# A change to a kernel

A Trainium2 kernel in Tile for eight cores. Each change is traced through the code before it is run; then its result is given, and at the end why.

## The inputs

From the reference program:

~~~python
D_MODEL = 1024
BATCH = 1
SEQ = 1024
DEPTH = 1
GDN_HEADS = 8
GDN_DK = 128
GDN_DV = 128
CONV_K = 4
CHUNK = 64
DSA_HEADS = 8
DSA_DH = 128
KV_RANK = 256
IDX_HEADS = 8
IDX_DIM = 64
TOPK_MAX = 256
Q_BLOCK = 128
NUM_BUCKETS = 32
MAX_DISTANCE = 128
EPS = 1e-6
GDN_W = GDN_HEADS * GDN_DV
DSA_W = DSA_HEADS * DSA_DH
SPLITS = (GDN_HEADS * GDN_DK, GDN_HEADS * GDN_DK, GDN_W,
          GDN_W, GDN_HEADS, GDN_HEADS,
          DSA_W, KV_RANK, DSA_W,
          IDX_HEADS * IDX_DIM, IDX_DIM, IDX_HEADS,
          2 * D_MODEL)
PROJ_W = sum(SPLITS)
kernel_name = 'hybrid_gdn_dsa_gated_merge_block'
_drawn_inputs = setup_float32
def setup_float32(seed: int = 0) -> dict:
    key = jax.random.key(0)
    ks = jax.random.split(key, 20)
    nrm = jax.random.normal
    D = D_MODEL
    x = nrm(ks[0], (BATCH, SEQ, D), jnp.float32)
    c = nrm(ks[1], (BATCH, D), jnp.float32)
    norm_g = 1.0 + 0.02 * nrm(ks[2], (DEPTH, D), jnp.float32)
    w_ada = nrm(ks[3], (DEPTH, D, 3 * D), jnp.float32) * D ** -0.5
    b_ada = 0.01 * nrm(ks[4], (DEPTH, 3 * D), jnp.float32)
    w_in = nrm(ks[5], (DEPTH, D, PROJ_W), jnp.float32) * D ** -0.5
    conv_w = nrm(ks[6], (DEPTH, CONV_K, 2 * GDN_HEADS * GDN_DK + GDN_W), jnp.float32) * CONV_K ** -0.5
    a_log = jnp.log(jax.random.uniform(ks[7], (DEPTH, GDN_HEADS), jnp.float32, 1.0, 16.0))
    dt = jnp.exp(jax.random.uniform(ks[8], (DEPTH, GDN_HEADS), jnp.float32,
                                    math.log(1e-3), math.log(1e-1)))
    dt_bias = jnp.log(jnp.expm1(dt))
    gdn_norm_g = 1.0 + 0.02 * nrm(ks[9], (DEPTH, GDN_DV), jnp.float32)
    w_o_gdn = nrm(ks[10], (DEPTH, GDN_W, D), jnp.float32) * GDN_W ** -0.5
    kv_norm_g = 1.0 + 0.02 * nrm(ks[11], (DEPTH, KV_RANK), jnp.float32)
    w_uk = nrm(ks[12], (DEPTH, KV_RANK, DSA_HEADS, DSA_DH), jnp.float32) * KV_RANK ** -0.5
    w_uv = nrm(ks[13], (DEPTH, KV_RANK, DSA_HEADS, DSA_DH), jnp.float32) * KV_RANK ** -0.5
    w_o_dsa = nrm(ks[14], (DEPTH, DSA_W, D), jnp.float32) * DSA_W ** -0.5
    w_out = nrm(ks[15], (DEPTH, D, D), jnp.float32) * D ** -0.5
    rel_bias = 0.5 * nrm(ks[16], (NUM_BUCKETS, DSA_HEADS), jnp.float32)
    final_g = 1.0 + 0.02 * nrm(ks[17], (D,), jnp.float32)
    return {'x': x, 'c': c, 'norm_g': norm_g, 'w_ada': w_ada, 'b_ada': b_ada, 'w_in': w_in,
            'conv_w': conv_w, 'a_log': a_log, 'dt_bias': dt_bias, 'gdn_norm_g': gdn_norm_g,
            'w_o_gdn': w_o_gdn, 'kv_norm_g': kv_norm_g, 'w_uk': w_uk, 'w_uv': w_uv,
            'w_o_dsa': w_o_dsa, 'w_out': w_out, 'rel_bias': rel_bias, 'final_g': final_g}
def setup_float32(seed=0):
    import zlib
    import numpy as np
    out = dict(_drawn_inputs(seed))
    spreads = {}
    factors = {'norm_g': 5.61,
     'b_ada': 6.559,
     'gdn_norm_g': 28.98,
     'kv_norm_g': 8.0,
     'rel_bias': 3.61,
     'final_g': 7.96}
    for name, (base, spread) in spreads.items():
        noise = np.random.default_rng([zlib.crc32(name.encode()), seed]).standard_normal(out[name].shape)
        drawn = base * np.exp(spread * noise) if base else spread * noise
        out[name] = __import__('jax').numpy.asarray(drawn.astype(out[name].dtype))
    for name, factor in factors.items():
        out[name] = (out[name] * factor).astype(out[name].dtype)
    return out
def setup_inputs():
    return {k: jnp.asarray(v).astype(jnp.bfloat16) for k, v in setup_float32(0).items()}
~~~

## The kernel

This version passes the check below. Parts that the changes do not touch are left out, as marked.

~~~python
import math
import numpy as np
import concourse.bass as bass
from concourse import mybir
dt = mybir.dt
F32, BF, HF = dt.float32, dt.bfloat16, dt.float16
ALU = mybir.AluOpType
ACTF = mybir.ActivationFunctionType
AX = mybir.AxisListType
GROUPS = [list(range(8))]
NEG = -1.0e30
EPS = 1e-6
N_BISECT = 12
def input_shard_spec():
    eight = ("core_a", "core_b", "hbm")
    return {
        "w_ada": (None, None, eight),
        "b_ada": (None, eight),
        "a_log": (None, eight),
        "dt_bias": (None, eight),
    }
def _bucket(n):
    n = max(n, 0)
    if n < 16:
        return n
    v = 16 + int(np.float32(np.log(np.float32(n) / np.float32(16.0))) / np.float32(math.log(8.0)) * np.float32(16))
    return min(v, 31)
def _consts():
    i = np.arange(128)
    ident = np.eye(128, dtype=np.float32)
    tri = (i[:, None] <= i[None, :]).astype(np.float32)
    c32 = np.concatenate([ident, tri], 1)
    lv = []
    for s in (1, 2, 4, 8, 16, 32, 64):
        j, k = i[:, None], i[None, :]
        m = ((j // (2 * s) == k // (2 * s)) & ((j // s) % 2 == 0) & ((k // s) % 2 == 1)).astype(np.float32)
        lv.append(m)
    lv = np.concatenate(lv, 1).astype(np.float16)
    oh = np.zeros((8, 32, 376), np.float32)
    for c in range(8):
        for u in range(376):
            n = 128 + 8 * 15 + c - u
            if n >= 0:
                oh[c, _bucket(n), u] = 1.0
    tpos = (8 * i[:, None] + np.arange(8)[None, :]).astype(np.float32)
    sel = np.zeros((8, 16, 2), np.float16)
    for c in range(8):
        sel[c, c, 0] = 1
        sel[c, 8 + c, 1] = 1
    e48 = (np.arange(48)[:, None] % 16 == np.arange(16)[None, :]).astype(np.float16)
    return c32, lv, oh.astype(np.float16), tpos, sel, e48
def kernel(tc, ins, outs):
    nc = tc.nc
    c32_np, lv_np, oh_np, tpos_np, sel_np, e48_np = _consts()
    c32_d = nc.inline_tensor(c32_np, name="kc32")
    lv_d = nc.inline_tensor(lv_np, name="klv")
    oh_d = nc.inline_tensor(oh_np, name="koh")
    tpos_d = nc.inline_tensor(tpos_np, name="ktpos")
    sel_d = nc.inline_tensor(sel_np, name="ksel")
    e48_d = nc.inline_tensor(e48_np, name="ke48")
    x = ins["x"][0]
    w_in = ins["w_in"][0]
    wink = w_in.rearrange("(k p) n -> p k n", p=128)
    import contextlib
    es = contextlib.ExitStack()
    with es:
        const = es.enter_context(tc.sbuf_pool(name="const", bufs=1))
        wp = es.enter_context(tc.sbuf_pool(name="wp", bufs=1))
        act = es.enter_context(tc.sbuf_pool(name="act", bufs=1))
        ar = es.enter_context(tc.sbuf_pool(name="ar", bufs=1))
        wk = es.enter_context(tc.sbuf_pool(name="wk", bufs=2))
        ps = es.enter_context(tc.psum_pool(name="ps", bufs=3))
        psw = es.enter_context(tc.psum_pool(name="psw", bufs=2))
        QO, UO, CO = 30720, 38912, 45088
        def mm(tag="d"):
            return ps.tile([128, 512], F32, name="mm" + tag, tag=tag)
        def mmh(tag="d"):
            return ps.tile([128, 1024], HF, name="mmh" + tag, tag=tag)
        def half():
            return psw.tile([128, 512], F32, name="w", tag="w")
        dma = nc.sync.dma_start
        pid = nc.sync.partition_id()
        adma = nc.scalar.dma_start
        wrm = const.tile([128, 1], F32, name="wrm")
        nc.vector.memset(wrm[:], 0.0)
        nc.scalar.activation(wrm[:], wrm[:], ACTF.Silu)
        vec = const.tile([8, 128], BF, name="vec")
        dma(out=vec[:], in_=ins["c"].rearrange("o (k p) -> (o k) p", p=128))
        c32 = const.tile([128, 256], F32, name="c32")
        dma(out=c32[:], in_=c32_d[:, :])
        ident = c32[:, 0:128]
        tri = c32[:, 128:256]
        wada = wp.tile([128, 8, 384], BF, name="wada", offset=0)
        wav = ins["w_ada"][0].rearrange("(k p) n -> p k n", p=128)
        dma(out=wada[:, 0:4], in_=wav[:, 0:4])
        xo = act.tile([128, 1024], BF, name="xo")
        dma(out=xo[:], in_=x.rearrange("(l r) d -> l r d", r=8)[:, bass.ds(pid, 1), :].rearrange("l r d -> l (r d)"))
        dma(out=wada[:, 4:8], in_=wav[:, 4:8])
        vec1 = const.tile([14, 128], BF, name="vec1")
        adma(out=vec1[8:11], in_=ins["b_ada"].rearrange("o (k p) -> (o k) p", p=128))
        adma(out=vec1[0:8], in_=ins["norm_g"].rearrange("o (k p) -> (o k) p", p=128))
        adma(out=vec1[11:13], in_=ins["kv_norm_g"].rearrange("o (k p) -> (o k) p", p=128))
        adma(out=vec1[13:14], in_=ins["gdn_norm_g"][:, :])
        gate0 = []
        gateh = []
        gate1 = []
        gate2 = []
        gate3 = []
        wkv = wp.tile([128, 8, 272], BF, name="wkv", offset=6144)
        dma(out=wkv[:, :, 0:256], in_=wink[:, :, 5136:5392])
        wg = wp.tile([128, 8, 8, 128], BF, name="wg", offset=20992)
        wgv = w_in[:, 0:4096].rearrange("(k p) (g h n) -> p k g h n", p=128, g=4, h=8)
        dma(out=wg[:, :, 1], in_=wgv[:, :, 1, bass.ds(pid, 1), :].rearrange("p k h n -> p k (h n)"))
        wki = wp.tile([128, 8, 2, 64], BF, name="wki", offset=10752)
        gate0.append(dma(out=wki[:, :, 0], in_=wink[:, :, 6928:6992]))
        gate0.append(dma(out=wkv[:, :, 256:272], in_=wink[:, :, 4096:4112]))
        alog = const.tile([128, 2], BF, name="alog")
        adma(out=alog[:, 0:1], in_=ins["a_log"][:, :].broadcast_to([128, 1]))
        adma(out=alog[:, 1:2], in_=ins["dt_bias"][:, :].broadcast_to([128, 1]))
        rb = const.tile([32, 2, 8], BF, name="rb")
        adma(out=rb[:, 0], in_=ins["rel_bias"][:, :])
        adma(out=rb[:, 1], in_=ins["rel_bias"][31:32, :].broadcast_to([32, 8]))
        tpos = const.tile([128, 1], F32, name="tpos")
        dma(out=tpos[:], in_=tpos_d[:, bass.ds(pid, 1)])
        sel = const.tile([16, 2], HF, name="sel")
        dma(out=sel[:], in_=sel_d[bass.ds(pid, 1), :, :].rearrange("o p n -> (o p) n"))
        oh = const.tile([32, 376], HF, name="oh")
        dma(out=oh[:], in_=oh_d[bass.ds(pid, 1), :, :].rearrange("o p n -> (o p) n"))
        vec2 = const.tile([12, 128], BF, name="vec2")
        conv_v = ins["conv_w"][0].rearrange("j (g h n) -> j g h n", g=3, h=8)
        for j in range(4):
            dma(out=vec2[3 * j:3 * j + 3],
                in_=conv_v[j, :, bass.ds(pid, 1), :].rearrange("g h n -> (g h) n"))
        gateh.append(dma(out=wg[:, :, 0], in_=wgv[:, :, 0, bass.ds(pid, 1), :].rearrange("p k h n -> p k (h n)")))
        wqi = wp.tile([128, 8, 512], BF, name="wqi", offset=12800)
        gate1.append(dma(out=wqi[:], in_=wink[:, :, 6416:6928]))
        wwi = wp.tile([128, 8, 8], BF, name="wwi")
        dma(out=wwi[:], in_=wink[:, :, 6992:7000])
        for g in (2,):
            (gate0 if g == 0 else gate3).append(dma(out=wg[:, :, g], in_=wgv[:, :, g, bass.ds(pid, 1), :].rearrange("p k h n -> p k (h n)")))
        e48 = const.tile([48, 16], HF, name="e48")
        dma(out=e48[:], in_=e48_d[:, :])
        lv = const.tile([128, 7, 128], HF, name="lv")
        dma(out=lv[:], in_=lv_d.rearrange("p (s n) -> p s n", s=7))
        late = gate2
        late.append(dma(out=wg[:, :, 4], in_=w_in[:, 4112:5136].rearrange("(k p) (h n) -> p k h n", p=128, h=8)[:, :, bass.ds(pid, 1), :].rearrange("p k h n -> p k (h n)")))
        wuk = wp.tile([128, 2, 128], BF, name="wuk", offset=57856)
        late.append(dma(out=wuk[:], in_=ins["w_uk"][0].rearrange("(t p) h d -> p t h d", p=128)[:, :, bass.ds(pid, 1), :].rearrange("p t h d -> p t (h d)")))
        late.append(dma(out=wg[:, :, 3], in_=wgv[:, :, 3, bass.ds(pid, 1), :].rearrange("p k h n -> p k (h n)")))
        late.append(dma(out=wg[:, :, 5], in_=w_in[:, 5392:6416].rearrange("(k p) (h n) -> p k h n", p=128, h=8)[:, :, bass.ds(pid, 1), :].rearrange("p k h n -> p k (h n)")))
        glv = w_in[:, 7000:9048].rearrange("(k p) (g h n) -> p k g h n", p=128, g=2, h=8)
        for g in range(2):
            late.append(dma(out=wg[:, :, 6 + g], in_=glv[:, :, g, bass.ds(pid, 1), :].rearrange("p k h n -> p k (h n)")))
        wuv = wp.tile([128, 2, 8, 128], BF, name="wuv", offset=53760)
        late.append(dma(out=wuv[:], in_=ins["w_uv"][0].rearrange("(t p) h d -> p t h d", p=128)))
        def wsq(n, o):
            v = ins[n][0].rearrange("(k p) n -> p k n", p=128)
            t = wp.tile([128, 8, 1024], BF, name=n, offset=o)
            for j in range(4):
                late.append(dma(out=t[:, 2 * j:2 * j + 2], in_=v[:, 2 * j:2 * j + 2]))
            return t
        wod = wsq("w_o_dsa", 0)
        wog = wsq("w_o_gdn", 37376)
        fg = const.tile([128, 1024], BF, name="fg")
        late.append(dma(out=fg[:], in_=ins["final_g"].rearrange("(o n) -> o n", o=1).broadcast_to([128, 1024])))
        wout = wsq("w_out", 20992)
        def gate(dmas, on):
            for d in dmas:
                tc.add_manual_dep(d.ins, on.ins.name, mybir.DependencyInfo(mybir.DependencyClass.Sync, mybir.DependencyReason.DATA), reason="hold for the exchange")
        mhalf = const.tile([128, 16], F32, name="mhalf")
        nc.gpsimd.memset(mhalf[:], -0.5)
        identh = const.tile([128, 128], HF, name="identh")
        nc.vector.tensor_copy(identh[:], ident)
        identb = const.tile([128, 128], BF, name="identb")
        nc.vector.tensor_copy(identb[:], ident)
        negm = const.tile([128, 128], BF, name="negm")
        nc.vector.tensor_scalar(negm[:], tri, -1.0, -NEG, ALU.add, ALU.mult)
        ones32 = const.tile([128, 128], F32, name="ones32")
        nc.gpsimd.memset(ones32[:], 1.0)
        ones1 = const.tile([128, 1], BF, name="ones1")
        nc.gpsimd.memset(ones1[:], 1.0)
        io8 = const.tile([128, 8], F32, name="io8")
        nc.gpsimd.iota(io8[:], pattern=[[1, 8]], base=0, channel_multiplier=0, allow_small_or_imprecise_dtypes=True)
        p2 = const.tile([128, N_BISECT + 1], F32, name="p2")
        for n in range(N_BISECT + 1):
            nc.gpsimd.memset(p2[:, n:n + 1], 0.5 ** n)
        esel = const.tile([128, 8, 8, 16], BF, name="esel")
        nc.gpsimd.tensor_copy(esel[:], identb[:].rearrange("p (b q) -> p b q", q=16).unsqueeze(2).broadcast_to([128, 8, 8, 16]))
        cols = const.tile([128, 34], F32, name="cols")
        pv = mmh()
        nc.tensor.transpose(pv[:, 0:8].bitcast(BF), vec[:], identb[0:8, 0:8])
        nc.vector.tensor_copy(cols[:, 0:8], pv[:, 0:8].bitcast(BF))
        sc = const.tile([128, 8], HF, name="sc")
        nc.scalar.activation(sc[:], cols[:, 0:8], ACTF.Silu)
        pv1 = mmh()
        nc.tensor.transpose(pv1[:, 0:14].bitcast(BF), vec1[:], identb[0:14, 0:14])
        nc.vector.tensor_copy(cols[:, 8:22], pv1[:, 0:14].bitcast(BF))
        def gather(dst, src, pat="R p f -> S p R f", rearr=False, stream=None, ns=None):
            with tc.collective(replica_groups=GROUPS, shared_outs=[dst], sems=1, stream=stream) as cc:
                (r,) = cc.sems
                kw = {"rearrange": pat} if rearr else {"repeat": pat}
                inc = cc.remote_dma_broadcast_einops(dst, src, remote_sem=r, **kw)
                cc.wait_inc(r, inc, acquire=[dst], expected_ns=ns)
        def rstd(out, ss, n, scale, eps):
            t = wk.tile([128, n], F32, name="rst%d" % n, tag="rst")
            nc.vector.tensor_scalar(t[:], ss, scale, eps, ALU.mult, ALU.add)
            nc.gpsimd.tensor_tensor(out, t[:], mhalf[:, 0:n], ALU.pow)
        junk = ar.tile([128, 1024], BF, name="junk", offset=QO)
        ssx = act.tile([128, 2], F32, name="ssx")
# ... lines 210 to 212 left out
        rx = act.tile([128, 1], F32, name="rx")
        rstd(rx[:], ssx[:, 0:1], 1, 1.0 / 1024, EPS)
        xr = wk.tile([128, 1024], F32, name="xr", tag="f4", bufs=2)
        nc.vector.tensor_scalar(xr[:], xo[:], rx[:], None, ALU.mult)
        xT = ar.tile([128, 1024], HF, name="xT", offset=QO + 2048)
# ... lines 218 to 226 left out
        hTa = ar.tile([128, 8, 1024], HF, name="hTa", offset=0)
        gather(hTa[:], xT[:], stream="h", ns=6500)
        pm = mm()
        for j in range(3):
            for k in range(8):
                nc.tensor.matmul(pm[:, j:j + 1], wada[:, k, 128 * j:128 * j + 128], sc[:, k:k + 1], start=(k == 0), stop=(k == 7))
        mod_own = const.tile([128, 3], F32, name="mod_own")
        mo = nc.vector.tensor_add(mod_own[:], pm[:, 0:3], cols[:, 16:19])
        gate(gate0, mo)
        mod = const.tile([128, 8, 3], F32, name="mod")
        gather(mod[:], mod_own[:], ns=1200)
        modf = mod[:].rearrange("p r j -> p (r j)")
        gg = const.tile([128, 8], F32, name="gg")
        nc.vector.scalar_tensor_tensor(gg[:], modf[:, 8:16], 1.0, cols[:, 8:16], ALU.add, ALU.mult)
        alf = act.tile([128, 2], F32, name="alf")
        nc.gpsimd.tensor_copy(alf[:], alog[:])
        ea = act.tile([128, 1], F32, name="ea")
        nc.scalar.activation(ea[:], alf[:, 0:1], ACTF.Exp)
        nc.scalar.activation(wrm[:], ea[:], ACTF.Silu)
        hT = act.tile([128, 8, 128], HF, name="hT")
# ... lines 247 to 253 left out
        gsm = const.tile([128, 8], HF, name="gsm")
        nc.gpsimd.tensor_scalar(gsm[:], modf[:, 16:24], 0.25, 0.0, ALU.mult, ALU.add)
        gd = nc.dram_tensor("gate_row", (1024,), HF)
        dma(out=gd.rearrange("(k p) -> p k", p=128), in_=gsm[:])
        gr = act.tile([128, 1024], HF, name="gr")
        late.append(dma(out=gr[:], in_=gd.rearrange("(o n) -> o n", o=1).broadcast_to([128, 1024])))
        nc.gpsimd.tensor_copy(wki[:, :, 1], wki[:, :, 0])
        kvo = act.tile([128, 512], HF, name="kvo")
# ... lines 262 to 272 left out
        ssc = act.tile([128, 1], F32, name="ssc")
        nc.scalar.activation(junk[:, 0:256], pc[:, 0:256], ACTF.Square, accum_out=ssc[:])
        rc = act.tile([128, 1], F32, name="rc")
        rstd(rc[:], ssc[:], 1, 1.0 / 256, EPS)
        ckn = act.tile([128, 256], F32, name="ckn")
# ... lines 278 to 284 left out
        kva = ar.tile([128, 8, 512], HF, name="kva", offset=16384)
        gather(kva[:], kvo[:], stream="kv", ns=3500)
        kvn = kva[:].rearrange("p r (s b q) -> p s b r q", s=4, b=8)
        ckN = act.tile([128, 2, 8, 128], HF, name="ckN")
        for t in range(2):
            nc.gpsimd.tensor_copy(ckN[:, t].rearrange("p b (r q) -> p b r q", r=8), kvn[:, t])
        kiN = act.tile([128, 8, 128], HF, name="kiN")
        nc.scalar.copy(kiN[:].rearrange("p b (r q) -> p b r q", r=8), kvn[:, 2])
        abN = act.tile([16, 8, 128], HF, name="abN")
# ... lines 294 to 297 left out
        for kt in (1, 3):
            v = hTa[:, :, 128 * kt:128 * kt + 128]
            nc.gpsimd.tensor_scalar(v, v, gg[:, kt:kt + 1], modf[:, kt:kt + 1], ALU.mult, ALU.add)
        with tc.issue_after(last.ins):
            for kt in (5, 6, 7):
                v = hTa[:, :, 128 * kt:128 * kt + 128]
# ... lines 304 to 307 left out
        rbd = const.tile([32, 8], HF, name="rbd")
        nc.vector.tensor_sub(rbd[:], rb[:, 0], rb[:, 1])
        rsel = ar.tile([32, 16 * 129], HF, name="rsel", offset=CO)
# ... lines 311 to 317 left out
        bias = const.tile([128, 256], HF, name="bias")
        nc.vector.tensor_copy(bias[:].rearrange("p (a r q) -> p a r q", a=2, r=8), pb[:, 0:256].rearrange("p (a q r) -> p a r q", a=2, r=8))
        dg = ar.tile([128, 12, 128], HF, name="dg", offset=CO + 4224)
        for i in range(12):
            nc.gpsimd.tensor_scalar(dg[:, i], identh[:], cols[:, 22 + i:23 + i], 0.0, ALU.mult, ALU.add)
        up = ar.tile([128, 3, 1028], HF, name="up", offset=UO)
        nc.gpsimd.memset(up[:, :, 0:4], 0.0)
        qkv = ar.tile([128, 4, 1024], HF, name="qkv", offset=QO)
        lastm = [None]
        def proj(g, hf, tag="d"):
            p = mm(tag)
            for k in range(8):
                m = nc.tensor.matmul(p[:].rearrange("p (r n) -> p r n", r=4), wg[:, k, g], hTa[:, 4 * hf:4 * hf + 4, 128 * k:128 * k + 128], start=(k == 0), stop=(k == 7))
            lastm[0] = m
            return p
        with tc.issue_after(lkv.ins):
            for g in (1, 0):
                upv = up[:, g, 4:1028].rearrange("p (b q r) -> p r b q", b=8, r=8)
# ... lines 336 to 342 left out
        with tc.issue_after(lastq.ins):
            qiT = act.tile([128, 4, 128], HF, name="qiT")
# ... lines 345 to 352 left out
            wis = act.tile([128, 8], F32, name="wis")
            nc.vector.tensor_copy(wis[:], pwi[:, 0:8])
            wab = act.tile([128, 8], F32, name="wab")
            nc.vector.tensor_scalar(wab[:], wis[:], -1.0, None, ALU.mult)
            nc.vector.tensor_max(wab[:], wab[:], wis[:])
            wsg = act.tile([128, 8], F32, name="wsg")
            nc.vector.tensor_scalar(wsg[:], wis[:], 0.0, None, ALU.is_ge)
            nc.vector.tensor_scalar(wsg[:], wsg[:], 2.0, -1.0, ALU.mult, ALU.add)
            dsg = act.tile([128, 8, 128], HF, name="dsg")
            for h in range(8):
                nc.gpsimd.tensor_scalar(dsg[:, h], identh[:], wsg[:, h:h + 1], 0.0, ALU.mult, ALU.add)
            kidx = wk.tile([128, 1024], F32, name="kidx", tag="f4", bufs=2)
            nc.gpsimd.iota(kidx[:].rearrange("p (b r q) -> p b r q", b=8, r=8), pattern=[[128, 8], [1, 8], [8, 16]], base=0, channel_multiplier=0, allow_small_or_imprecise_dtypes=True)
            cmask = const.tile([128, 1024], BF, name="cmask")
            nc.vector.tensor_scalar(cmask[:], kidx[:], tpos[:], -NEG, ALU.is_gt, ALU.mult)
        sps = [half(), half()]
        for hf in range(2):
            for h in range(0, 8, 2):
# ... lines 371 to 374 left out
                for j in range(2):
                    rl = wk.tile([128, 512], HF, name="rl", tag="rl", bufs=3)
# ... lines 377 to 381 left out
        rmx = act.tile([128, 1], F32, name="rmx")
        rmn = act.tile([128, 1], F32, name="rmn")
        rm2 = act.tile([128, 4], F32, name="rm2")
# ... lines 385 to 389 left out
        tsb = wk.tile([128, 1024], F32, name="tsb", tag="f4", bufs=2)
# ... lines 391 to 394 left out
        dcol = act.tile([128, N_BISECT + 1], F32, name="dcol")
        ncol = act.tile([128, N_BISECT + 1], F32, name="ncol")
        rng = act.tile([128, 1], F32, name="rng")
# ... lines 398 to 400 left out
        mid = act.tile([128, 1], F32, name="mid")
        nc.vector.tensor_copy(mid[:], dcol[:, 1:2])
        cnt = act.tile([128, 1], F32, name="cnt")
        stp = act.tile([128, 1], F32, name="stp")
        jc = act.tile([128, 1024], dt.uint8, name="jc")
# ... lines 406 to 410 left out
        usb = wk.tile([128, 1024], F32, name="usb", tag="f4", bufs=2)
# ... lines 412 to 415 left out
        m8 = act.tile([128, 8], F32, name="m8")
        nc.vector.max(m8[:], usb[:])
        j8 = act.tile([128, 8], F32, name="j8")
        thr = act.tile([128, 1], F32, name="thr")
        nc.vector.scalar_tensor_tensor(j8[:], io8[:], cnt[:], m8[:], ALU.is_equal, ALU.mult, accum_out=thr[:])
        mb = act.tile([128, 1024], BF, name="mb")
# ... lines 422 to 434 left out
        zz = act.tile([128, 2, 8], F32, name="zz")
        nc.vector.tensor_scalar(zz[:, 0], pabv[:, 0], alf[:, 1:2], None, ALU.add)
        nc.vector.tensor_scalar(zz[:, 1], pabv[:, 1], -1.0, None, ALU.mult)
        za = act.tile([128, 2, 8], F32, name="za")
        nc.vector.scalar_tensor_tensor(za[:], zz[:], -1.0, zz[:], ALU.mult, ALU.max)
        nc.scalar.activation(za[:], za[:], ACTF.Tanh, scale=0.5)
        epst = const.tile([128, 1], F32, name="epst")
        nc.gpsimd.memset(epst[:], EPS)
        halft = const.tile([128, 1], F32, name="halft")
        nc.gpsimd.memset(halft[:], 0.5)
        sq = ar.tile([128, 2, 1024], BF, name="sq", offset=CO + 8192)
# ... lines 446 to 457 left out
        with tc.issue_after(lsil.ins):
            nc.scalar.activation(za[:], za[:], ACTF.Ln, scale=0.5, bias=halft[:])
            sp = act.tile([128, 2, 8], F32, name="sp")
# ... lines 461 to 464 left out
            dd = act.tile([128, 2, 8], F32, name="dd")
            nc.vector.tensor_scalar(dd[:].rearrange("p a b -> p (a b)"), pdc[:, 0:16], ea[:], -1.0, ALU.mult, ALU.mult)
            ds = act.tile([128, 8], F32, name="ds")
            nc.gpsimd.tensor_tensor(ds[:], dd[:, 0], sp[:, 1], ALU.subtract)
            lss = act.tile([128, 2, 8], F32, name="lss")
            nc.scalar.activation(lss[:].rearrange("p a b -> p (a b)"), pss[:, 0:16], ACTF.Ln, bias=epst[:])
            gp = nc.gpsimd
            hk = act.tile([128, 8], F32, name="hk")
            lcat = act.tile([128, 3, 8], F32, name="lcat")
            lk = act.tile([128, 8], F32, name="lk")
# ... lines 475 to 479 left out
            l3 = act.tile([128, 3, 16], BF, name="l3")
            lr = act.tile([128, 2, 16], F32, name="lr")
# ... lines 482 to 490 left out
            lT = act.tile([48, 128], BF, name="lT")
            nc.scalar.copy(lT[:], plt[0:48, 0:128].bitcast(BF))
            ecat = act.tile([128, 4, 8], F32, name="ecat")
            nc.scalar.activation(ecat[:, 0:3], lcat[:, 0:3], ACTF.Exp)
            nc.scalar.activation(ecat[:, 3], dd[:, 1], ACTF.Exp)
            beta = act.tile([128, 8], F32, name="beta")
            nc.scalar.activation(beta[:], sp[:, 1], ACTF.Exp, scale=-1.0)
        Yf = ar.tile([128, 8, 128], HF, name="Yf", offset=CO)
        atT = ar.tile([128, 8, 128], HF, name="atT", offset=CO + 2048)
        id4 = identh[:].unsqueeze(1).broadcast_to([128, 4, 128])
        def expo(which, hf, tag):
            pe = mm(tag)
            for b4 in range(4):
                b = 4 * hf + b4
                o = pe[:, 128 * b4:128 * b4 + 128]
                nc.tensor.matmul(o, e48[:, 8 * which + b:8 * which + b + 1].broadcast_to([48, 128]), lT[:], start=True, stop=False)
                nc.tensor.matmul(o, identb[:], negm[:], start=False, stop=True)
            e = wk.tile([128, 512], F32, name="eE", tag="eE", bufs=3)
            for b4 in range(4):
                b = 4 * hf + b4
                nc.scalar.activation(e[:, 128 * b4:128 * b4 + 128], pe[:, 128 * b4:128 * b4 + 128], ACTF.Exp, bias=lk[:, b:b + 1])
            return e
        bX, bY, bB = [None, None], [None, None], [None, None]
        for hf in range(2):
# ... lines 515 to 519 left out
            B = wk.tile([128, 4, 128], HF, name="B", tag="B", bufs=2)
            nc.vector.tensor_mul(B[:].rearrange("p a b -> p (a b)"), pkk[:], e[:])
            bB[hf] = B
            B0 = wk.tile([128, 4, 128], HF, name="B0", tag="B0", bufs=2)
# ... lines 524 to 527 left out
            X = wk.tile([128, 4, 128], HF, name="X", tag="X", bufs=4)
            nc.vector.tensor_sub(X[:], id4, p1[:].rearrange("p (a b) -> p a b", a=4))
            Y = wk.tile([128, 4, 128], HF, name="Y", tag="Y", bufs=4)
            nc.gpsimd.tensor_sub(Y[:], id4, B0[:])
            bX[hf], bY[hf] = X, Y
        vb = ar.tile([128, 8, 128], HF, name="vb", offset=CO + 4096)
        kbe = ar.tile([128, 8, 128], HF, name="kbe", offset=CO + 6144)
        kd = ar.tile([128, 8, 128], HF, name="kd", offset=CO + 8192)
        for s in range(1, 7):
            for hf in range(2):
                X, Y = bX[hf], bY[hf]
                Bs = wk.tile([128, 4, 128], HF, name="Bs", tag="Bs", bufs=5)
# ... lines 540 to 543 left out
                M1 = wk.tile([128, 4, 128], HF, name="M1", tag="M1", bufs=2)
# ... lines 545 to 550 left out
                if s < 6:
# ... lines 552 to 555 left out
                    Xn = wk.tile([128, 4, 128], HF, name="X", tag="X", bufs=4)
                    nc.vector.tensor_add(Xn[:].rearrange("p a b -> p (a b)"), X[:].rearrange("p a b -> p (a b)"), pX[:])
                    Yn = wk.tile([128, 4, 128], HF, name="Y", tag="Y", bufs=4)
# ... lines 559 to 582 left out
        nWT = ar.tile([128, 8, 128], HF, name="nWT", offset=CO + 10240)
        for hf in range(2):
            pw = mm("g")
            for b4 in range(4):
                b = 4 * hf + b4
                nc.tensor.matmul(pw[:, 128 * b4:128 * b4 + 128], kbe[:, b], Yf[:, b], start=True, stop=True)
            nc.scalar.activation(nWT[:, 4 * hf:4 * hf + 4].rearrange("p a b -> p (a b)"), pw[:], ACTF.Copy, scale=-1.0)
        og = ar.tile([128, 8, 128], F32, name="og", offset=UO)
        ro = act.tile([128, 8], F32, name="ro")
        on = ar.tile([128, 8, 128], HF, name="on", offset=CO + 6144)
        oas = ar.tile([128, 8, 128], BF, name="oas", offset=UO + 4096)
        jg = act.tile([128, 128], BF, name="jg")
        oss = act.tile([128, 8], F32, name="oss")
        S16 = None
        S32 = None
        for b in range(8):
            pvn = mm("g")
            nc.tensor.matmul(pvn[:, 0:128], Yf[:, b], vb[:, b], start=True, stop=(b == 0))
            if b > 0:
                nc.tensor.matmul(pvn[:, 0:128], nWT[:, b], S16[:], start=False, stop=True)
            vn = wk.tile([128, 128], HF, name="vn", tag="vn")
            nc.scalar.copy(vn[:], pvn[:, 0:128])
            po = mm("g")
            nc.tensor.matmul(po[:, 0:128], atT[:, b], vn[:], start=True, stop=True)
            if b > 0:
                nc.tensor.matmul(po[:, 128:256], qkv[:, 0, 128 * b:128 * b + 128], S16[:], start=True, stop=True)
                o1 = wk.tile([128, 128], F32, name="o1", tag="o1")
                nc.scalar.activation(o1[:], po[:, 128:256], ACTF.Copy, scale=ecat[:, 1, b:b + 1])
                nc.vector.tensor_add(og[:, b], o1[:], po[:, 0:128])
            else:
                nc.vector.tensor_copy(og[:, b], po[:, 0:128])
            nc.scalar.activation(jg[:], og[:, b], ACTF.Square, accum_out=oss[:, b:b + 1])
            if b < 7:
                pS = mm("g")
                nc.tensor.matmul(pS[:, 0:128], kd[:, b], vn[:], start=True, stop=True)
                n16 = wk.tile([128, 128], HF, name="S16", tag="S16")
                n32 = wk.tile([128, 128], F32, name="S32", tag="S32")
                if b == 0:
                    nc.vector.tensor_copy(n16[:], pS[:, 0:128])
                    nc.vector.tensor_copy(n32[:], pS[:, 0:128])
                else:
                    nc.vector.scalar_tensor_tensor(n16[:], S32[:], ecat[:, 3, b:b + 1], pS[:, 0:128], ALU.mult, ALU.add)
                    nc.vector.scalar_tensor_tensor(n32[:], S32[:], ecat[:, 3, b:b + 1], pS[:, 0:128], ALU.mult, ALU.add)
                S16, S32 = n16, n32
        pend = tc.cur_priority
        wukT = act.tile([128, 2, 128], BF, name="wukT")
        pu = mmh()
        for t in range(2):
            nc.tensor.transpose(pu[:, 128 * t:128 * t + 128].bitcast(BF), wuk[:, t], identb[:])
        nc.vector.tensor_copy(wukT[:].rearrange("p t n -> p (t n)"), pu[:, 0:256].bitcast(BF))
        qbT = ar.tile([128, 1024], HF, name="qbT", offset=24576)
        for hf in range(2):
            p = proj(4, hf)
            nc.scalar.activation(qbT[:, 512 * hf:512 * hf + 512], p[:], ACTF.Copy, scale=128.0 ** -0.5)
        qls = ar.tile([128, 8, 2, 128], HF, name="qls", offset=16384)
        for t in range(2):
            for hf in range(2):
                p = mm()
                nc.tensor.matmul(p[:], wukT[:, t], qbT[:, 512 * hf:512 * hf + 512], start=True, stop=True)
                nc.any.tensor_copy(qls[:, 4 * hf:4 * hf + 4, t], p[:].rearrange("p (r n) -> p r n", r=4))
        qlr = act.tile([128, 8, 2, 128], HF, name="qlr")
        gather(qlr[:].rearrange("p h t n -> p h (t n)"), qls[:].rearrange("p h t n -> p h (t n)"), "R p S f -> S p R f", True, stream="q", ns=2300)
        qlT = act.tile([128, 2, 8, 8, 16], HF, name="qlT")
        for t in range(2):
            nc.gpsimd.tensor_copy(qlT[:, t].rearrange("p b h q -> p h b q"), qlr[:, :, t].rearrange("p h (b q) -> p h b q", b=8))
        for hf in range(2):
            p = proj(3, hf)
            th = wk.tile([128, 512], HF, name="th", tag="rl", bufs=3)
            nc.scalar.activation(th[:], p[:], ACTF.Tanh, scale=0.5)
            nc.vector.scalar_tensor_tensor(qkv[:, 3, 512 * hf:512 * hf + 512], th[:], 1.0, p[:], ALU.add, ALU.mult)
        zgs = ar.tile([128, 8, 384], HF, name="zgs", offset=24576)
        for hf in range(2):
            p = proj(5, hf)
            th = wk.tile([128, 512], HF, name="th", tag="rl", bufs=3)
            nc.scalar.activation(th[:], p[:], ACTF.Tanh, scale=0.5)
            nc.vector.scalar_tensor_tensor(zgs[:, 4 * hf:4 * hf + 4, 0:128], th[:].rearrange("p (r n) -> p r n", r=4), 1.0, p[:].rearrange("p (r n) -> p r n", r=4), ALU.add, ALU.mult)
        for r2 in range(4):
            p = mm()
            for j in range(2):
                for k in range(8):
                    nc.tensor.matmul(p[:, 256 * j:256 * j + 256].rearrange("p (g n) -> p g n", g=2), hTa[:, 2 * r2 + j, 128 * k:128 * k + 128], wg[:, k, 6:8], start=(k == 0), stop=(k == 7))
            nc.scalar.activation(zgs[:, 2 * r2:2 * r2 + 2, 128:384], p[:].rearrange("p (r n) -> p r n", r=2), ACTF.Tanh, scale=0.5)
        zgr = act.tile([128, 8, 384], HF, name="zgr")
        gather(zgr[:], zgs[:], "R p S f -> S p R f", True, stream="z", ns=3000)
        hp2 = tc.high_priority(offset=tc.cur_priority - pend)
        hp2.__enter__()
        for h4 in range(2):
            c4 = slice(4 * h4, 4 * h4 + 4)
            rstd(ro[:, c4], oss[:, c4], 4, 1.0 / 128, EPS)
            nc.vector.tensor_mul(on[:, c4], og[:, c4], ro[:, c4].unsqueeze(2).broadcast_to([128, 4, 128]))
            poT = mmh("g")
            for b4 in range(4):
                nc.tensor.transpose(poT[:, 128 * b4:128 * b4 + 128], on[:, 4 * h4 + b4], identh[:])
            nc.vector.scalar_tensor_tensor(
                oas[:].rearrange("p r (b q) -> p r b q", b=8)[:, :, c4],
                poT[:, 0:512].rearrange("p (b q r) -> p r b q", b=4, r=8), cols[:, 21:22],
                qkv[:, 3].rearrange("p (r b q) -> p r b q", r=8, b=8)[:, :, c4], ALU.mult, ALU.mult)
        oaT = act.tile([128, 8, 128], BF, name="oaT")
        gather(oaT[:], oas[:], "R p S f -> S p R f", True, stream="o", ns=1500)
        hp2.__exit__(None, None, None)
        ckt = ar.tile([128, 8, 2, 128], HF, name="ckt", offset=12288)
        for t in range(2):
            p = mmh()
            for b in range(8):
                nc.tensor.transpose(p[:, 128 * b:128 * b + 128], ckN[:, t, b], identh[:])
            nc.any.tensor_copy(ckt[:, :, t], p[:].rearrange("p (b n) -> p b n", b=8))
        olT = ar.tile([128, 2, 8, 8, 16], HF, name="olT", offset=0)
        for b in (0, 1, 2, 3, 7, 6, 5, 4):
            n = 128 * (b + 1)
            Ls = []
            for c0 in range(0, b + 1, 4):
                c1 = min(c0 + 4, b + 1)
                L = mm("g") if b in (6, 4) else half()
                o = L[:, 0:128 * (c1 - c0)]
                for t in range(2):
                    nc.tensor.matmul(o, qlT[:, t, b].rearrange("p h q -> p (h q)"), ckN[:, t, c0:c1].rearrange("p b n -> p (b n)"), start=(t == 0), stop=False)
                for kb in range(max(c0, b - 1), c1):
                    bo = 128 if kb == b else 0
                    nc.tensor.matmul(L[:, 128 * (kb - c0):128 * (kb - c0) + 128], identh[:], bias[:, bo:bo + 128], start=False, stop=False)
                nc.tensor.matmul(o, esel[:, b].rearrange("p h q -> p (h q)"), mb[:, 128 * c0:128 * c1], start=False, stop=True)
                Ls.append((o, 128 * c0, 128 * c1))
            nmx = wk.tile([128, 3], F32, name="nmx", tag="nmx")
            for i, (o, a0, a1) in enumerate(Ls):
                nc.vector.tensor_reduce(nmx[:, i:i + 1], o, AX.X, ALU.max, negate=True)
            nm = nmx[:, 0:1]
            if len(Ls) == 2:
                nc.vector.tensor_tensor(nmx[:, 2:3], nmx[:, 0:1], nmx[:, 1:2], ALU.min)
                nm = nmx[:, 2:3]
            P = ar.tile([128, 1024], HF, name="P", offset=4096, bufs=2)
            sm = wk.tile([128, 2], F32, name="sm", tag="sm")
            for i, (o, a0, a1) in enumerate(Ls):
                nc.scalar.activation(P[:, a0:a1], o, ACTF.Exp, bias=nm, accum_out=sm[:, i:i + 1])
            if len(Ls) == 2:
                nc.vector.tensor_add(sm[:, 0:1], sm[:, 0:1], sm[:, 1:2])
            nc.vector.reciprocal(sm[:, 0:1], sm[:, 0:1])
            nc.vector.tensor_scalar(P[:, 0:n], P[:, 0:n], sm[:, 0:1], None, ALU.mult)
            pp = mmh()
            for kb in range(b + 1):
                nc.tensor.transpose(pp[:, 128 * kb:128 * kb + 128], P[:, 128 * kb:128 * kb + 128], identh[:])
            PT = ar.tile([128, 1024], HF, name="PT", offset=8192, bufs=2)
            nc.any.tensor_copy(PT[:, 0:n], pp[:, 0:n])
            po = mm()
            for t in range(2):
                for kb in range(b + 1):
                    nc.tensor.matmul(po[:, 128 * t:128 * t + 128], ckt[:, kb, t], PT[:, 128 * kb:128 * kb + 128], start=(kb == 0), stop=(kb == b))
            nc.any.tensor_copy(olT[:, :, b].rearrange("p t h q -> p t (h q)"), po[:, 0:256].rearrange("p (t n) -> p t n", t=2))
        mbv = ar.tile([128, 1024], BF, name="mbv", offset=QO)
        mga = ar.tile([128, 1024], BF, name="mga", offset=QO + 2048)
        for i in range(2):
            sl = slice(512 * i, 512 * i + 512)
            p = mm("g")
            for h in range(8):
                nc.tensor.matmul(p[:], oaT[:, h], wog[:, h, sl], start=(h == 0), stop=(h == 7))
            nc.vector.scalar_tensor_tensor(mga[:, sl].rearrange("p (h n) -> p h n", h=4), zgr[:, 4 * i:4 * i + 4, 128:256], 1.0, p[:].rearrange("p (h n) -> p h n", h=4), ALU.add, ALU.mult)
        obg = ar.tile([128, 8, 128], BF, name="obg", offset=UO)
        for hh in range(2):
            p = mm()
            for h4 in range(4):
                h = 4 * hh + h4
                for t in range(2):
                    nc.tensor.matmul(p[:, 128 * h4:128 * h4 + 128].rearrange("p (b q) -> p b q", q=16), wuv[:, t, h], olT[:, t, :, h, :], start=(t == 0), stop=(t == 1))
            nc.vector.tensor_mul(obg[:, 4 * hh:4 * hh + 4], p[:].rearrange("p (a b) -> p a b", a=4), zgr[:, 4 * hh:4 * hh + 4, 0:128])
        for i in range(2):
            sl = slice(512 * i, 512 * i + 512)
            p = mm()
            for h in range(8):
                nc.tensor.matmul(p[:], obg[:, h], wod[:, h, sl], start=(h == 0), stop=(h == 7))
            nc.vector.scalar_tensor_tensor(mbv[:, sl].rearrange("p (h n) -> p h n", h=4), zgr[:, 4 * i:4 * i + 4, 256:384], 1.0, p[:].rearrange("p (h n) -> p h n", h=4), ALU.add, ALU.mult)
        mT = ar.tile([128, 8, 128], BF, name="mT", offset=CO)
        for i in range(2):
            p = mm("g")
            for k4 in range(4):
                k = 4 * i + k4
                o = p[:, 128 * k4:128 * k4 + 128]
                nc.tensor.matmul(o, mbv[:, 128 * k:128 * k + 128], identb[:], start=True, stop=False)
                nc.tensor.matmul(o, mga[:, 128 * k:128 * k + 128], identb[:], start=False, stop=True)
            if i == 0:
                nc.vector.tensor_copy(mT[:, 0:4].rearrange("p a b -> p (a b)"), p[:])
            else:
                nc.scalar.copy(mT[:, 4:8].rearrange("p a b -> p (a b)"), p[:])
        y = ar.tile([128, 1024], F32, name="y", offset=CO + 2048)
        yf = ar.tile([128, 1024], F32, name="yf", offset=CO + 6144)
        junk2 = ar.tile([128, 1024], BF, name="junk2", offset=QO)
        ssy = act.tile([128, 2], F32, name="ssy")
        for i in range(2):
            sl = slice(512 * i, 512 * i + 512)
            p = mm()
            for k in range(8):
                nc.tensor.matmul(p[:], mT[:, k], wout[:, k, sl], start=(k == 0), stop=(k == 7))
            nc.vector.tensor_mul(y[:, sl], p[:], gr[:, sl])
            nc.vector.tensor_add(y[:, sl], y[:, sl], xo[:, sl])
            nc.scalar.activation(junk2[:, sl], y[:, sl], ACTF.Square, accum_out=ssy[:, i:i + 1])
            nc.vector.tensor_mul(yf[:, sl], y[:, sl], fg[:, sl])
        sst = act.tile([128, 1], F32, name="sst")
        nc.vector.tensor_add(sst[:], ssy[:, 0:1], ssy[:, 1:2])
        ry = act.tile([128, 1], F32, name="ry")
        rstd(ry[:], sst[:], 1, 1.0 / 1024, EPS)
        yo = ar.tile([128, 1024], BF, name="yo", offset=CO + 10240)
        nc.vector.tensor_scalar(yo[:, 0:512], yf[:, 0:512], ry[:], None, ALU.mult)
        nc.scalar.activation(yo[:, 512:1024], yf[:, 512:1024], ACTF.Copy, scale=ry[:])
        fin = wp.tile([128, 8, 1024], BF, name="fin", offset=0)
        gather(fin[:], yo[:])
        nc.sync.dma_start(out=outs[0][0].rearrange("(l r) d -> l r d", r=8), in_=fin[:])
~~~

## The check

Each version is built for the chip and then run in the instruction-level simulator with its race detector on. The run must end, and the outputs must be finite and agree with the reference within bounds. A version can fail by a data race, a semaphore race, a deadlock, NaN or inf, wrong values, a read of memory that it has not written, or a refusal by the build. The simulator fills memory that was never written with NaN and refuses most reads of bytes that still belong to an earlier tile. Tile gives a tile its slot at its first write; tiles of one tag take their slots in the order in which the code first writes them, while other ready work may be reordered; a deadlock over slots is found when the kernel is built. The race detector takes semaphore waits and drains, with what follows from them, as order. Queue order serves between TensorE's matmuls and transposes, except in the row-tile case below; on another engine it does not order a compute instruction's write after an earlier compute instruction's read, whatever the distance. It also counts as data races, when nothing orders them, two engines on one PSUM bank and 32-partition quadrant, reads included; two matmuls from different row tiles of one tiling mode into one bank and quadrant; and two Pool instructions in which different Q7 cores both read or both write the same 16 partitions, the cores being counted from each operand's start partition. A wait on an engine's compute instruction covers its earlier compute instructions. Most reads of SBUF or PSUM bytes last written under another tensor's name are refused, padding included.

## Change 1, to the kernel above

~~~diff
--- before.py
+++ after.py
@@ -2,6 +2,7 @@
 import numpy as np
 import concourse.bass as bass
 from concourse import mybir
+from concourse.libnrt import PhysicalAddress, get_dma_mask_from_physical, logical_to_physical_core_id
 dt = mybir.dt
 F32, BF, HF = dt.float32, dt.bfloat16, dt.float16
 ALU = mybir.AluOpType
@@ -781,5 +782,16 @@
         nc.vector.tensor_scalar(yo[:, 0:512], yf[:, 0:512], ry[:], None, ALU.mult)
         nc.scalar.activation(yo[:, 512:1024], yf[:, 512:1024], ACTF.Copy, scale=ry[:])
         fin = wp.tile([128, 8, 1024], BF, name="fin", offset=0)
-        gather(fin[:], yo[:])
+        def route(src, node):
+            dst = logical_to_physical_core_id(src - src % 8, node, trn_type="TRN2")
+            own = logical_to_physical_core_id(src, node, trn_type="TRN2")
+            return PhysicalAddress.from_phys(dst), get_dma_mask_from_physical(own, dst)
+        with tc.collective(replica_groups=GROUPS, shared_outs=[fin[:]], sems=1) as cc:
+            for arm in tc.SwitchCoreId([mybir.EngineType.Pool]):
+                r = arm.logical % 8
+                to, mask = route(arm.logical, arm.node_id_4)
+                cc.remote_dma(fin[:, r], yo[:], remote_sem=cc.sems[0], pid=to.pnc, routing_id=to.rid, dma_engine_mask=mask)
+                if r == 0:
+                    inc = sum(bin(route(arm.logical + j, arm.node_id_4)[1]).count("1") for j in range(8))
+                    cc.wait_inc(cc.sems[0], inc, acquire=[fin[:]])
         nc.sync.dma_start(out=outs[0][0].rearrange("(l r) d -> l r d", r=8), in_=fin[:])
~~~

### Trace

1. The diff, in order.
 - Imports: three helpers for physical core ids and DMA masks. No buffer is touched.
 - `route(src, node)`: maps a logical core to core `src - src % 8` of its group, and gives that target's address and an engine mask.
 - `gather(fin[:], yo[:])` is removed. With it go a broadcast to all eight cores and `cc.wait_inc(r, inc, acquire=[dst])` on every core.
 - A new collective over `fin`, one semaphore, a per-core switch on the Pool engine, one `cc.remote_dma` of `yo` (128 x 1024 BF) into `fin[:, r]`, and a wait under `if r == 0`.
 - The last line, `nc.sync.dma_start(out=outs[0][0]..., in_=fin[:])`, is unchanged and stands outside the switch.

2. Shapes. `yo` is [128, 1024] BF, 2048 bytes per partition. `fin` is [128, 8, 1024] BF, 16384 bytes, and `fin[:, r]` is [128, 1024] at byte 2048*r. For r = 0 it covers bytes 0 to 2047, for r = 3 bytes 6144 to 8191, for r = 7 bytes 14336 to 16383. The eight slices tile `fin` without overlap. Source and destination match in dtype and size, and both lie in SBUF. No cast is involved.

3. Row order at the output. `xo` on core `pid` holds rows `8*l + pid`. The output view is `"(l r) d -> l r d"` with r = 8, so slot r must hold core r's rows. `r = arm.logical % 8` agrees with that if the logical id within the group is the partition id, as `bass.ds(pid, 1)` in the loads takes it. This is the same slot order that the old gather gave.

4. Targets. For logical 0: `src - src % 8` = 0. For logical 3: 3 - 3 = 0. For logical 7: 7 - 7 = 0. For logical 11 in another group the target would be 8. Every core of the group therefore sends to core 0 alone, its own slice included for r = 0. Nobody sends to cores 1 to 7.

5. Count on core 0. Does the wait cover eight arrivals? `inc` sums the set bits of the masks of `route(arm.logical + j, ...)` for j = 0..7. With arm.logical = 0 that gives sources 0, 1, ..., 7, all with target 0, so each source's own mask is counted once. If each participating engine posts one increment, which fits the Trainium skill's page on DMA bandwidth and descriptors for how completions are counted, the total is reached only when all eight transfers have landed. The exact increment of `remote_dma` is in the library and not printed. Nothing printed contradicts the sum. A wait for the full total cannot be met by a subset, as each source contributes only its own share.

6. Semaphore race on core 0. One semaphore receives increments of eight transfers, and there is one wait, for the whole sum. Different senders' increments mix, but no intermediate value is waited for. That suspicion closes on the `inc` line.

7. Earlier contents of `fin`'s bytes. `wod = wsq("w_o_dsa", 0)` occupies wp bytes 0 to 16383: 8 * 1024 * 2 = 16384. `fin` has offset=0 and the same size. So the bytes of `fin` are exactly those of `w_o_dsa`, last written under that name by four weight DMAs and read by the `obg` by `wod` matmuls. Can a peer's write land on core 0 while its matmuls still read `wod`? The matmuls precede `mbv`, `mT`, `y` and `yo` on core 0, but a faster peer is not bound by that. `shared_outs=[fin[:]]` is declared to the collective as in `gather`, and Tile's collectives have ready signals that peers wait for. The declaration names the same tensor that the remote DMA writes, so the readiness of core 0 is what that declaration covers. No fault is printed here.

8. Reading `yo` on the sender. Vector writes columns 0 to 511 and Scalar writes 512 to 1023. `yo[:]` is the tracked source of the remote DMA, so Tile must place both waits before the Pool arm. After the switch nothing rewrites `yo`, so a late source read meets no later write.

9. Engine legality. The new DMA goes from Pool, source and destination SBUF; it is neither a transpose nor a PSUM access. Its partition dimension is dim 0 with step one row. Nothing here is refused on the printed facts.

10. Now who writes `fin` on each core before the final store?
 - Core 0: slots 0 to 7 from the eight senders, and `cc.wait_inc(..., acquire=[fin[:]])` precedes the read.
 - Core 1: its arm has r = 1, sends `yo` to core 0's `fin[:, 1]`, and skips `if r == 0`. No transfer targets core 1 by step 4. No local instruction writes `fin`.
 - Core 7: likewise, with slot 7 on core 0.
 On cores 1 to 7 `fin` thus gets no byte at all.

11. Does a line keep cores 1 to 7 from reading it? `nc.sync.dma_start(out=outs[0][0]..., in_=fin[:])` is outside `for arm in tc.SwitchCoreId(...)` and has no core condition. It runs on all eight. The removed gather's broadcast was what filled `fin` there. On core 1 the store reads wp bytes 0 to 16383, last written as `w_o_dsa` (step 7), under the name `fin`. The check refuses most reads of bytes last written under another tensor's name. The declaration in `shared_outs` moves no data.

12. Could these cores hang instead? They wait for no increment from `fin`'s semaphore, and core 0's total depends only on their sends, which are issued before the store. So no cycle stands ahead of the read. If the bytes were let through, cores 1 to 7 would store weights as output, which would be wrong values only where those outputs are compared.

13. Weighing. Core 0's path holds up: slots, count and acquire agree. On seven of eight cores the unconditional store reads a tile that nothing has filled and whose bytes belong to `w_o_dsa`, on every schedule. Wrong values would come only after that read. The remaining doubt is whether the simulator treats the collective's declaration as a write. The forecast is a refused read of another tile's data.

Verdict before the run: it reads memory that it has not written, or goes out of bounds (chance of passing: 14 in 100).

### Result

The version read memory that it had not written, or went out of bounds.

~~~text
concourse.bass_interp.WorkerFailure: Worker process crashed during simulation: 2 (exit code 1), 4 (exit code 1), 6 (exit code 1), 7 (exit code 1), 8 (exit code 1)
Worker 2 raised RuntimeError: Attempt to read data for sbuf tensor fin_2038 (id: 285) accessed memory that's potentially conflicting with
- w_o_dsa_177 (line 159, id: 27)
(The other workers' errors are in this exception's `raised`, and on stderr.)
~~~

## Trying a fix

Step 11 found this fault. Worker 2's message names `fin_2038` (id 285) over `w_o_dsa_177` (id 27), the bytes of step 7. The repair must leave the gather on core 0 and make the final store run only where `fin` is filled.

~~~diff
--- before.py
+++ after.py
@@ -795,3 +795,5 @@
                     inc = sum(bin(route(arm.logical + j, arm.node_id_4)[1]).count("1") for j in range(8))
                     cc.wait_inc(cc.sems[0], inc, acquire=[fin[:]])
-        nc.sync.dma_start(out=outs[0][0].rearrange("(l r) d -> l r d", r=8), in_=fin[:])
+        for arm in tc.SwitchCoreId([mybir.EngineType.Pool]):
+            if arm.logical % 8 == 0:
+                nc.gpsimd.dma_start(out=outs[0][0].rearrange("(l r) d -> l r d", r=8), in_=fin[:])
~~~

Only core 0 now reads `fin`, after the count that `cc.wait_inc` announces; the join of the first switch pads the other arms, so no core should hang. The store moves to Pool because the switch names that engine. The new risk is that cores 1 to 7 leave `outs[0]` unwritten, which fails if each core's output is compared. Faults in the masks or the count may also have been hidden. The repair is somewhat likelier to pass than not. Chance of passing: 62 in 100.

The patched version passed the check.

The run confirms that no core now reads stale bytes of `fin`, that the masks and the count hold, and that the check accepts `outs[0]` left unwritten on cores 1 to 7. The patched version was not run on a chip. The patch cures the fault and adds no wait. It gives up the store's issue from `nc.sync`. Another place for it, untested, is the `if r == 0` arm after `cc.wait_inc`.

## Why change 1 failed

The deciding rule, that a read of bytes last written under another tensor's name is refused, is the checker's. Before the change the broadcast in `gather` wrote all of `fin` on every core. The join does not replace it: it pads the other arms' count, so the store's wait is met there without data.

On a chip, cores 1 to 7 would store old weight bytes as output (not run). Whether that damages the result depends on whether those outputs are used or shared, which nothing printed settles.

The trace in hindsight. Steps 10 and 11 decided it, and both hold. The count of 16384 bytes and the slot offsets of step 2 recount correctly.

Step 12 is false in "They wait for no increment from `fin`'s semaphore": the store after the join waits for the largest count over the arms, which the join pads on cores 1 to 7. Its conclusion that no hang comes first still holds.

Step 5 assumed the increment that `remote_dma` posts, and step 7 assumed that `shared_outs` guards core 0's old bytes. The passing run of the patched version supports both in the simulator. Step 13's doubt was settled by the refusal: the collective's declaration does not count as a write.

To carry over. When a broadcast to all cores is replaced by sends to fewer cores, list for each core who writes the destination, and check that every later read of it runs only on cores where the bytes it reads have been written.
